# A change to a kernel

A Trainium2 kernel in raw Bass. Each change is traced through the code before it is run; then its result is given, and at the end why.

## The inputs

From the reference program:

~~~python
D_MODEL = 1024
BATCH = 1
SEQ = 1024
DEPTH = 1
EPS = 1e-6
CONV_WIDTH = 3
D_CONV = D_MODEL
GLA_HEADS = 4
GLA_DK = D_MODEL // 2
GLA_DV = D_MODEL
GLA_HEAD_DK = GLA_DK // GLA_HEADS
GLA_HEAD_DV = GLA_DV // GLA_HEADS
GLA_LOWRANK = 16
GLA_TAU = 16.0
GLA_CHUNK = 64
PEER_HEADS = 8
PEER_NKEYS = 128
PEER_EXPERTS = PEER_NKEYS ** 2
PEER_TOPK = 16
PEER_QDIM = 256
PEER_TOK_BLOCK = 128
IN_SIZES = (D_CONV, D_CONV, D_CONV,
            GLA_DK, GLA_DK, GLA_DV, GLA_DV,
            GLA_LOWRANK, GLA_LOWRANK,
            D_MODEL, D_MODEL)
IN_SPLITS = tuple(int(s) for s in np.cumsum(IN_SIZES)[:-1])
W_IN_COLS = int(sum(IN_SIZES))
kernel_name = 'hybrid_shortconv_gla_peer_encoder_block'
_drawn_inputs = setup_inputs
def setup_inputs(seed: int = 0) -> dict:
    key = jax.random.key(seed)
    ks = jax.random.split(key, 24)
    def nrm(k, shape, scale):
        return jax.random.normal(k, shape, jnp.float32) * scale
    L = DEPTH
    return {
        'x': nrm(ks[0], (BATCH, SEQ, D_MODEL), 1.0),
        'norm1_g': 1.0 + nrm(ks[1], (L, D_MODEL), 0.02),
        'w_in': nrm(ks[2], (L, D_MODEL, W_IN_COLS), D_MODEL ** -0.5),
        'conv_w': nrm(ks[3], (L, CONV_WIDTH, D_CONV), CONV_WIDTH ** -0.5),
        'conv_b': nrm(ks[4], (L, D_CONV), 0.01),
        'wa_proj': nrm(ks[5], (L, D_CONV, D_MODEL), D_CONV ** -0.5),
        'decay_up_f': nrm(ks[6], (L, GLA_LOWRANK, GLA_DK), GLA_LOWRANK ** -0.5),
        'decay_bias_f': 1.0 + nrm(ks[7], (L, GLA_DK), 0.5),
        'decay_up_b': nrm(ks[8], (L, GLA_LOWRANK, GLA_DK), GLA_LOWRANK ** -0.5),
        'decay_bias_b': 1.0 + nrm(ks[9], (L, GLA_DK), 0.5),
        'gla_norm_g': 1.0 + nrm(ks[10], (L, GLA_DV), 0.02),
        'wb_proj': nrm(ks[11], (L, GLA_DV, D_MODEL), GLA_DV ** -0.5),
        'gate_bias': nrm(ks[12], (L, 2, D_MODEL), 0.01),
        'w_out': nrm(ks[13], (L, D_MODEL, D_MODEL), D_MODEL ** -0.5),
        'norm2_g': 1.0 + nrm(ks[14], (L, D_MODEL), 0.02),
        'peer_wq': nrm(ks[15], (L, D_MODEL, PEER_HEADS * PEER_QDIM), D_MODEL ** -0.5),
        'peer_keys': nrm(ks[16], (L, PEER_HEADS, 2, PEER_NKEYS, PEER_QDIM // 2), (PEER_QDIM // 2) ** -0.5),
        'peer_u': nrm(ks[17], (L, PEER_EXPERTS, D_MODEL), D_MODEL ** -0.5),
        'peer_v': nrm(ks[18], (L, PEER_EXPERTS, D_MODEL), (PEER_HEADS * PEER_TOPK) ** -0.5),
        'final_norm_g': 1.0 + nrm(ks[19], (D_MODEL,), 0.02),
    }
def setup_inputs(seed=0):
    import zlib
    import numpy as np
    out = dict(_drawn_inputs(seed))
    spreads = {}
    factors = {'conv_b': 8.0,
     'decay_up_f': 2.949,
     'decay_up_b': 2.887,
     'gla_norm_g': 8.0,
     'gate_bias': 8.0,
     'norm2_g': 8.0,
     'final_norm_g': 2.839}
    for name, (base, spread) in spreads.items():
        noise = np.random.default_rng([zlib.crc32(name.encode()), seed]).standard_normal(out[name].shape)
        drawn = base * np.exp(spread * noise) if base else spread * noise
        out[name] = __import__('jax').numpy.asarray(drawn.astype(out[name].dtype))
    for name, factor in factors.items():
        out[name] = (out[name] * factor).astype(out[name].dtype)
    return out
~~~

## The kernel

This version passes the check below. Parts that the changes do not touch are left out, as marked.

~~~python
import numpy as np
import concourse.bass as bass
from concourse import mybir
from contextlib import ExitStack
F32 = mybir.dt.float32
F32R = mybir.dt.float32r
U32 = mybir.dt.uint32
ALU = mybir.AluOpType
ACT = mybir.ActivationFunctionType
AX = mybir.AxisListType
P = 128
T = 1024
D = 1024
NB = T // P
NC = D // P
HALF = 512
# ... lines 17 to 20 left out
CH = 64
# ... lines 22 to 26 left out
NKEYS = 128
TOPK = 16
SLOTS = PH * TOPK
RING = 8
DB = 5
DT = DB * P
GROUP = 4
# ... lines 34 to 47 left out
class Weights:
    def __init__(self, ctx, nc, sem, tag):
# ... lines 50 to 53 left out
        self.high, self.split, self.used = sem(f"w_high_{tag}"), sem(f"w_split_{tag}"), sem(f"w_used_{tag}")
def load_weights(sp, w, stream, first, count):
    for s in range(2):
        sp.dma_start(w.raw[:, s], stream[first + s]).then_inc(w.loaded[s], 16)
    with sp.Fori(1, count // 2) as i:
        for s in range(2):
            sp.wait_ge(w.split, i * 2 + s - 1)
            sp.dma_start(w.raw[:, s], stream[bass.ds(i * 2 + (first + s), 1)].rearrange("o p k m -> (o p) k m")).then_inc(w.loaded[s], 16)
# ... lines 62 to 64 left out
def split_chunk(nc, pool, C, w, s, n, loaded16):
    pool.wait_ge(w.loaded[s], loaded16)
    C.settle(pool, "pool")
# ... lines 68 to 70 left out
def split_weights(nc, pool, C, w, count):
    for s in range(2):
        split_chunk(nc, pool, C, w, s, s, 16)
    with pool.Fori(1, count // 2) as i:
        for s in range(2):
            pool.wait_ge(w.used, i * 2 + s - 1)
# ... lines 77 to 161 left out
def gla_inputs(nc, A, C, xn_hi, xn_lo, qk, v, bcum):
    with ExitStack() as ctx:
# ... lines 164 to 177 left out
        with nc.Block() as block:
# ... lines 179 to 182 left out
            def _(pool):
# ... lines 184 to 188 left out
                pool.wait_ge(w.used, n_qk - 2)
                split_chunk(nc, pool, C, w, 0, n_qk - 1, 16 * (n_qk + 1) // 2)
                pool.wait_ge(w.used, n_qk - 1)
                split_chunk(nc, pool, C, w, 1, n_qk, 16 * (n_qk + 1) // 2)
                pool.wait_ge(w.used, n_qk)
                split_chunk(nc, pool, C, w, 0, n_qk + 1, 16 * (n_qk + 3) // 2)
            @block.tensor
            def _(pe):
                pe.wait_ge(w.split, 1)
                project(nc, w, 0, xn_hi, xn_lo, ps[:, 0]).then_inc(w.used, 1)
# ... lines 199 to 207 left out
                with pe.Fori(0, NH) as h:
                    for s in range(2):
                        pe.wait_ge(w.split, h * 2 + (2 + s))
                        pe.wait_ge(out_, h * 2 + (s + 1))
                        project(nc, w, 1 - s, xn_hi, xn_lo, ps[:, s]).then_inc(w.used, 1)
                pe.wait_ge(out_, 2 * NH + 2)
                with pe.Fori(0, NH) as h:
# ... lines 215 to 227 left out
            def _(act):
                act.wait_ge(w.used, 1)
                nc.scalar.copy(z[:], ps[:, 0].rearrange("p a b -> p (a b)")).then_inc(z_out, 1)
# ... lines 231 to 234 left out
                def key_and_query(h):
                    for s in range(2):
                        act.wait_ge(w.used, h * 2 + (s + 2))
                        C.settle(act, "act")
                        nc.scalar.mul(qk[:, bass.ds(h * 2 + s, 1)].rearrange("p o t -> p (o t)"), ps[:, s].rearrange("p a b -> p (a b)"),
# ... lines 240 to 247 left out
                with act.Fori(2, NH) as h:
                    key_and_query(h)
                act.wait_ge(summed, 2 * NH)
                def values(h):
                    for g in range(4):
                        act.wait_ge(v_done, h * 4 + (g + 1))
                        C.settle(act, "act")
                        nc.scalar.copy(v[:, bass.ds(h, 1), 2 * g:2 * g + 2].rearrange("p o b e -> p (o b e)"),
                                       ps[:, g // 2, g % 2]).then_inc(v_out, 1)
                with act.Fori(0, NH - 1) as h:
                    values(h)
                    for s in (1, 0):
                        act.wait_ge(w.loaded[s], h * 16 + 16 * ((n_qk + 1) // 2 + (2 if s == 0 else 1)))
                        nc.scalar.copy(w.hi[:, s], w.raw[:, s]).then_inc(v_high, 1)
                values(NH - 1)
            @block.vector
            def _(dve):
# ... lines 265 to 279 left out
                with dve.Fori(0, NH - 1) as h:
# ... lines 281 to 283 left out
def gla(nc, A, C, qk, v, bcum):
    with ExitStack() as ctx:
# ... lines 286 to 305 left out
        def head(tile, h):
            return tile[:, bass.ds(h, 1)].rearrange("p o t -> p (o t)")
        def sums(d, h):
            return bcum[:, d, bass.ds(h, 1)].rearrange("p o t -> p (o t)")
# ... lines 310 to 314 left out
        with nc.Block() as block:
            @block.vector
            def _(dve):
# ... lines 318 to 331 left out
                with dve.Fori(0, NH) as h:
                    for d in range(2):
# ... lines 334 to 338 left out
                        for g in range(2):
# ... lines 340 to 342 left out
                            C.settle(dve, "dve")
# ... lines 344 to 369 left out
            def _(pool):
                with pool.Fori(0, NH) as h:
                    pool.wait_ge(inter, h * (2 * US))
                    C.settle(pool, "pool")
                    nc.gpsimd.tensor_copy(v_h[:], v[:, bass.ds(h, 1)].rearrange("p o b e -> p (o b) e")).then_inc(v_in, 1)
                    for d in range(2):
# ... lines 376 to 379 left out
                        C.settle(pool, "pool")
                        nc.gpsimd.tensor_tensor(chunked(k_end[:]), at(d, h, LAST[d]), chunked(sums(d, h)), ALU.subtract).then_inc(d2, 1)
                        pool.wait_ge(ex_end, n + 1)
                        C.settle(pool, "pool")
                        nc.gpsimd.tensor_tensor(k_end[:], k_end[:], head(qk, h * 2), ALU.mult).then_inc(m_end, 1)
                        pool.wait_ge(ex_dec, n + 1)
                        C.settle(pool, "pool")
                        nc.gpsimd.tensor_tensor(q_dec[:], q_dec[:], head(qk, h * 2 + 1), ALU.mult).then_inc(m_dec, 1)
            @block.scalar
            def _(act):
                with act.Fori(0, NH) as h:
                    for d in range(2):
# ... lines 392 to 399 left out
                        C.settle(act, "act")
# ... lines 401 to 403 left out
                        C.settle(act, "act")
                        nc.scalar.activation(q_dec[:], sums(d, h), ACT.Exp, scale=1.0 / TAU).then_inc(ex_dec, 1)
                        for g in range(2):
# ... lines 407 to 409 left out
                            nc.scalar.copy(k_tok[:, 4 * g:4 * g + 4], sc_ps[:, g]).then_inc(tok, 1)
# ... lines 411 to 416 left out
            def _(pe):
                with pe.Fori(0, NH) as h:
                    pe.wait_ge(v_in, h + 1)
                    for d in range(2):
# ... lines 421 to 447 left out
                        def update(i):
                            c = i if d == 0 else NCH - 1 - i
                            rows = slice((c % 2) * CH, (c % 2 + 1) * CH)
                            pe.wait_ge(s_done, n * US + max(i - 1, 0))
                            nc.tensor.matmul(u_ps[:, i % 2], k_tok[rows, c // 2], v_h[rows, c // 2], start=True, stop=True,
# ... lines 453 to 470 left out
def gla_gate(nc, A, C, xn_hi, xn_lo, o, on_hi, on_lo):
    with ExitStack() as ctx:
# ... lines 473 to 478 left out
        with nc.Block() as block:
# ... lines 480 to 486 left out
            def _(pe):
                with pe.Fori(0, NC // 2) as i:
                    for s in range(2):
                        pe.wait_ge(w.split, i * 2 + (s + 1))
                        pe.wait_ge(silu, i * 2)
                        project(nc, w, s, xn_hi, xn_lo, ps[:, s]).then_inc(w.used, 1)
            @block.scalar
            def _(act):
                with act.Fori(0, NC // 2) as i:
                    for s in range(2):
                        act.wait_ge(w.used, i * 2 + (s + 1))
                        act.wait_ge(low, i * 2)
                        nc.scalar.activation(gated[:, s], ps[:, s].rearrange("p a b -> p (a b)"), ACT.Silu).then_inc(silu, 1)
                    for s in range(2):
                        act.wait_ge(mixed, i * 2 + (s + 1))
                        C.settle(act, "act")
                        nc.scalar.copy(chunk(on_hi, i * 2 + s), gated[:, s]).then_inc(high, 1)
            @block.vector
            def _(dve):
                with dve.Fori(0, NC // 2) as i:
# ... lines 507 to 514 left out
def chunk(tile, c):
    return tile[:, bass.ds(c, 1)].rearrange("p o t -> p (o t)")
def branch(nc, A, C, tag, stream, bias, act_hi, act_lo, xn_hi, xn_lo, m, add):
    with ExitStack() as ctx:
# ... lines 519 to 526 left out
        with nc.Block() as block:
# ... lines 528 to 534 left out
            def _(pe):
                with pe.Fori(0, NC // 2) as i:
                    for s in range(2):
                        pe.wait_ge(gated, i * 2)
                        pe.wait_ge(w.split, i * 4 + (2 * s + 1))
                        project(nc, w, 0, xn_hi, xn_lo, ps[:, s, 0]).then_inc(w.used, 1)
                        pe.wait_ge(w.split, i * 4 + (2 * s + 2))
                        pe.wait_ge(product, i * 2)
                        project(nc, w, 1, act_hi, act_lo, ps[:, s, 1]).then_inc(w.used, 1)
            @block.scalar
            def _(act):
                with act.Fori(0, NC // 2) as i:
                    for s in range(2):
                        act.wait_ge(w.used, i * 4 + (2 * s + 1))
                        act.wait_ge(mixed, i * 2)
                        C.settle(act, "act")
                        nc.scalar.activation(gate[:, s], flat(ps[:, s, 0]), ACT.Sigmoid, bias=C.col(bias, i * 2 + s)).then_inc(gated, 1)
            @block.vector
            def _(dve):
                with dve.Fori(0, NC // 2) as i:
                    for s in range(2):
                        dve.wait_ge(w.used, i * 4 + (2 * s + 2))
# ... lines 557 to 563 left out
def conv(nc, A, C, xn_hi, xn_lo, y_hi, y_lo):
    with ExitStack() as ctx:
# ... lines 566 to 574 left out
        with nc.Block() as block:
# ... lines 576 to 582 left out
            def _(pe):
                with pe.Fori(0, NC // 2) as i:
                    for n in range(6):
                        pe.wait_ge(w.split, i * 6 + (n + 1))
                        pe.wait_ge((ca_out, u_done, y_done)[n % 3], i * 2 + n // 3)
                        project(nc, w, n % 2, xn_hi, xn_lo, ps[:, n % 3]).then_inc(w.used, 1)
            @block.scalar
            def _(act):
                with act.Fori(0, NC // 2) as i:
                    for s in range(2):
                        act.wait_ge(w.used, i * 6 + (3 * s + 1))
                        act.wait_ge(u_done, i * 2 + s)
                        nc.scalar.copy(ca[:], flat(ps[:, 0])).then_inc(ca_out, 1)
                        act.wait_ge(y_done, i * 2 + (s + 1))
                        C.settle(act, "act")
                        nc.scalar.copy(chunk(y_hi, i * 2 + s), y[:]).then_inc(high, 1)
            @block.vector
            def _(dve):
# ... lines 601 to 603 left out
                with dve.Fori(0, NC // 2) as i:
                    for s in range(2):
                        c = i * 2 + s
                        dve.wait_ge(w.used, i * 6 + (3 * s + 2))
# ... lines 608 to 616 left out
                        dve.wait_ge(w.used, i * 6 + (3 * s + 3))
# ... lines 618 to 632 left out
def out_project(nc, A, C, m, x2, ss):
    with ExitStack() as ctx:
# ... lines 635 to 646 left out
        with nc.Block() as block:
# ... lines 648 to 663 left out
            def _(act):
                def split_m(b):
                    if b >= 2:
                        act.wait_ge(made, b - 1)
                    nc.scalar.copy(m_hi[:, b % 2], m[:, :, b * P:(b + 1) * P]).then_inc(m_high, 1)
                split_m(0)
                split_m(1)
                for k in range(NC):
                    act.wait_ge(w_in[k % 2], 16 * (k // 2 + 1))
                    nc.scalar.copy(w_hi[:, k], raw[:, k % 2]).then_inc(w_high, 1)
# ... lines 674 to 703 left out
def norm_second(nc, A, C, ident, x2, ss, rstd, xt_hi, xt_lo):
    with ExitStack() as ctx:
# ... lines 706 to 714 left out
        with nc.Block() as block:
# ... lines 716 to 725 left out
            def _(act):
                nc.scalar.activation(root[:], ss[:], ACT.Sqrt, bias=C.eps[:, 0:1], scale=1.0 / D).then_inc(rooted, 1)
                for b in range(NB):
                    act.wait_ge(turned, b + 1)
                    nc.scalar.copy(xt_hi[b // 4][:, :, (b % 4) * P:(b % 4 + 1) * P], ps[:, b % 2]).then_inc(high, 1)
# ... lines 731 to 758 left out
def route(nc, A, C, xt_hi, xt_lo, xe_hi, xe_lo, halves, dense_gates, experts, gates):
    with ExitStack() as ctx:
# ... lines 761 to 786 left out
        STEPS = 14
        def slots(tile, n, h):
            return tile[..., 0:n, bass.ds(h * TOPK, TOPK)]
        with nc.Block() as block:
# ... lines 791 to 795 left out
            def _(pe):
                pe.wait_ge(keys_in, 16)
                with pe.Fori(0, PH) as h:
                    for s in range(2):
                        pe.wait_ge(w.split, h * 2 + (s + 1))
                        pe.wait_ge(q_out, h * 2)
                        project(nc, w, s, xt_hi, xt_lo, q_ps[:, s]).then_inc(w.used, 1)
# ... lines 803 to 810 left out
            def _(act):
                def queries(used):
                    for s in range(2):
                        act.wait_ge(w.used, used + (s + 1))
                        nc.scalar.copy(q[:, s], q_ps[:, s].rearrange("p a b -> p (a b)")).then_inc(q_out, 1)
                def head(h, more):
                    for s in range(2):
                        act.wait_ge(made, h * 2 + (s + 1))
                        act.wait_ge(searched, h + 1)
                        nc.scalar.copy(s0[:, s], s_ps[:, s]).then_inc(s_out, 1)
# ... lines 821 to 825 left out
                nc.scalar.copy(xe_hi, xt_hi[1][:, :, 0:DT - HALF])
                nc.scalar.copy(xe_lo, xt_lo[1][:, :, 0:DT - HALF])
                queries(0)
                with act.Fori(0, PH - 1) as h:
# ... lines 830 to 832 left out
            def _(dve):
                with dve.Fori(0, PH // 2) as i:
                    for p in range(2):
                        h = i * 2 + p
                        steps = [0]
                        def link(ins, h=h, steps=steps):
# ... lines 839 to 841 left out
                            C.settle(dve, "dve")
# ... lines 843 to 859 left out
                        C.settle(dve, "dve")
                        rows = lambda t: lambda c: t[:, c // NB, c % NB]
                        top16(rows(s0), rows(s1), lambda c, a: top[:, c // NB, c % NB, 8 * a:8 * a + 8],
# ... lines 863 to 866 left out
                        C.settle(dve, "dve")
# ... lines 868 to 888 left out
            def _(pool):
# ... lines 890 to 895 left out
                def decode_head(h, p):
                    steps = [0]
                    def link(ins):
                        steps[0] += 1
                        ins.then_inc(picked_steps, 1)
                        pool.wait_ge(picked_steps, h * STEPS + steps[0])
                        C.settle(pool, "pool")
                    pool.wait_ge(decode, h + 1)
                    C.settle(pool, "pool")
# ... lines 905 to 917 left out
                    assert steps[0] == STEPS, steps[0]
# ... lines 919 to 921 left out
                for s in range(2):
                    pool.wait_ge(w.used, s + 1)
                    split_chunk(nc, pool, C, w, s, 2 + s, 32)
                with pool.Fori(0, PH // 2 - 1) as i:
                    for p in range(2):
                        for s in range(2):
                            pool.wait_ge(w.used, i * 4 + (2 * p + s + 3))
# ... lines 929 to 932 left out
def gate_tables(nc, A, C, ident, halves, gates, gate_chunks):
    BATCH = 8
    SLOT = 4
    QUADS = P // 4
    ROUNDS = P // BATCH // SLOT
    with ExitStack() as ctx:
        sb = lambda n, s, d=F32: ctx.enter_context(nc.sbuf_tensor(n, s, d))
        sem = ctx.enter_context(Semaphores(nc))
        table = sb("gt_table", [P, 2, NKEYS, 64])
        cols = sb("gt_cols", [P, 3, P])
        rows = sb("gt_rows", [P, SLOT, 2, BATCH, NKEYS])
# ... lines 944 to 952 left out
        with nc.Block() as block:
            @block.gpsimd
            def _(pool):
                nc.gpsimd.iota(iota[:], [[1, NKEYS]], base=0, channel_multiplier=0, allow_small_or_imprecise_dtypes=True).then_inc(counted, 1)
                for b in range(DB):
                    with pool.Fori(0, ROUNDS) as i:
                        for p in range(SLOT - 1):
                            pool.wait_ge(equaled, i * SLOT + (b * SLOT * ROUNDS + p + 1))
                            C.settle(pool, "pool")
                            nc.gpsimd.tensor_copy(gate8[:, p], cols[:, 2, bass.ds(i * (SLOT * BATCH) + p * BATCH, BATCH)]).then_inc(copied, 1)
                            pool.wait_ge(copied, i * (SLOT - 1) + (b * (SLOT - 1) * ROUNDS + p + 1))
                            nc.gpsimd.tensor_tensor(rows[:, p, 1], rows[:, p, 1], gate8[:, p].unsqueeze(2).to_broadcast([P, BATCH, NKEYS]),
                                                    ALU.mult).then_inc(gated_pool, 1)
            @block.tensor
            def _(pe):
                for b in range(DB):
# ... lines 969 to 973 left out
                    with pe.Fori(0, ROUNDS) as i:
                        for q in range(MADE):
                            p = q * 4 // BATCH
                            if q % 2 == 0 and p < SLOT - 1:
                                pe.wait_ge(gated_pool, i * (SLOT - 1) + (b * (SLOT - 1) * ROUNDS + p + 1))
                            elif q % 2 == 0:
                                pe.wait_ge(gated_dve, i + (b * ROUNDS + 1))
                            pe.wait_ge(out_, i * MADE + (b * QUADS + q + 1))
                            for t in range(4):
                                at = q % 2 * 4 + t
                                last = nc.tensor.matmul(g_ps[:, q % BANKS, t], rows[:, p, 1, at], rows[:, p, 0, at], start=(t == 0), stop=(t == 3),
                                                        skip_group_check=True)
                            last.then_inc(made, 1)
            @block.vector
            def _(dve):
                dve.sem_inc(made, MADE)
                dve.wait_ge(counted, 1)
                for b in range(DB):
                    dve.wait_ge(turned, b + 1)
                    if b:
                        dve.wait_ge(gated_pool, b * (SLOT - 1) * ROUNDS)
                    nc.vector.tensor_copy(cols[:], t_ps[:, 0:3]).then_inc(cols_out, 1)
                    dve.wait_ge(cols_out, b + 1)
                    C.settle(dve, "dve")
                    with dve.Fori(0, ROUNDS) as i:
                        for p in range(SLOT):
                            tokens = bass.ds(i * (SLOT * BATCH) + p * BATCH, BATCH)
                            dve.wait_ge(made, i * MADE + (b * QUADS + (p + 1) * BATCH // 4))
                            nc.vector.tensor_tensor(rows[:, p], iota[:].unsqueeze(1).unsqueeze(1).to_broadcast([P, 2, BATCH, NKEYS]),
                                                    cols[:, 0:2, tokens].unsqueeze(3).to_broadcast([P, 2, BATCH, NKEYS]), ALU.is_equal).then_inc(equaled, 1)
                        dve.wait_ge(equaled, i * SLOT + (b * SLOT * ROUNDS + SLOT))
                        nc.vector.tensor_tensor(rows[:, p, 1], rows[:, p, 1], cols[:, 2, tokens].unsqueeze(2).to_broadcast([P, BATCH, NKEYS]),
                                                ALU.mult).then_inc(gated_dve, 1)
            @block.scalar
            def _(act):
                act.sem_inc(out_, BANKS)
                for b in range(DB):
                    for n in range(2):
                        if b:
                            act.wait_ge(stored[n], 16 * b)
                        with act.Fori(0, QUADS // 2 // BANKS) as i:
                            for p in range(BANKS):
                                act.wait_ge(made, i * BANKS + (b * QUADS + n * QUADS // 2 + p + 1 + MADE))
                                C.settle(act, "act")
                                nc.scalar.copy(table[:, n, :, bass.ds((i * BANKS + p) * 4, 4)].rearrange("p k t -> p t k"), g_ps[:, p]).then_inc(out_, 1)
            @block.sync
            def _(sp):
                for b in range(DB):
                    for n in range(2):
                        sp.wait_ge(out_, b * QUADS + (n + 1) * QUADS // 2 + BANKS)
                        sp.dma_start(gate_chunks[:, :, b * P + n * 64:b * P + (n + 1) * 64].rearrange("a i t -> i a t"), table[:, n]).then_inc(stored[n], 16)
                for n in range(2):
                    sp.wait_ge(stored[n], 16 * DB)
def peer(nc, A, C, x2, rstd, xd_hi, xd_lo, experts, gates, gate_chunks):
    GROUPS = NKEYS // GROUP
    SIZES = (24, 24, 24, 24, 32)
    GU = max(SIZES)
    STEPS = len(SIZES)
    REST = GROUPS - (NB - DB) * 2 * STEPS
    assert REST >= 0 and sum(SIZES) == SLOTS and not any(n % RING for n in SIZES) and len(set(SIZES[:-1])) == 1 and STEPS % 2 == 1
    TURNS = DB * 2
    BANKS = 4
    with ExitStack() as ctx:
        sb = lambda n, s, d=F32: ctx.enter_context(nc.sbuf_tensor(n, s, d))
        sem = ctx.enter_context(Semaphores(nc))
        u_raw = sb("pe_u_raw", [P, 2, NC, P])
        u_hi, u_lo = sb("pe_u_hi", [P, 2, NC, P], F32R), sb("pe_u_lo", [P, 2, NC, P], F32R)
        v_raw = sb("pe_v_raw", [P, 2, D])
        v_hi, v_lo = sb("pe_v_hi", [P, GROUP, D], F32R), sb("pe_v_lo", [P, GROUP, D], F32R)
        g_in = sb("pe_g_in", [P, 2, DT])
        a = sb("pe_a", [P, DT])
        a_hi, a_lo = sb("pe_a_hi", [P, GROUP, DT], F32R), sb("pe_a_lo", [P, GROUP, DT], F32R)
        ring = sb("pe_ring", [P, RING, D])
        xt = sb("pe_xt", [P, D])
        acc = xt
        g2 = sb("pe_g2", [P, D])
        index = sb("pe_index", [P, 3, GU], U32)
        hidden = sb("pe_hidden", [P, 3, GU])
        weight = sb("pe_weight", [P, SLOTS])
        h_ps = ctx.enter_context(nc.psum_tensor("pe_h_ps", [P, 2, 2, HALF], F32))
        o_ps = ctx.enter_context(nc.psum_tensor("pe_o_ps", [P, BANKS, HALF], F32))
        ring_in = [sem(f"pe_ring_in{s}") for s in range(RING)]
        u_in, v_in, gate_in = ([sem(f"pe_{n}_in{s}") for s in range(2)] for n in ("u", "v", "g"))
        (rows_in, used, indexed, gelued, xt_ready, weighed, zeroed, summed, u_high, u_split, v_high, v_split,
# ... lines 1058 to 1063 stand in the diff
                for p in range(2):
                    body(i * 2 + p, SIZES[0], p)
            body(STEPS - 1, SIZES[-1], 2)
        def row_of(table, c):
            return table[bass.ds(c, 1)].rearrange("o p k -> (o p) k")
        with nc.Block() as block:
            @block.sync
            def _(sp):
                sp.dma_start(g2[:], A["norm2_g"].to_broadcast([P, D])).then_inc(rows_in, 16)
                ut, vt = A["peer_ut"].rearrange("c p k m -> c p (k m)"), A["peer_v"].rearrange("(c p) d -> c p d", p=P)
                def load_u(p, row):
                    sp.dma_start(u_raw[:, p].rearrange("p k m -> p (k m)"), row).then_inc(u_in[p], 16)
                def load_gate_and_v(p, c):
                    sp.dma_start(g_in[:, p], row_of(gate_chunks, c)).then_inc(gate_in[p], 16)
                    sp.dma_start(v_raw[:, p], row_of(vt, c)).then_inc(v_in[p], 16)
                for p in range(2):
                    load_u(p, ut[p])
                for p in range(2):
                    load_gate_and_v(p, p)
                for p in range(2):
                    sp.wait_ge(u_split, p + 1)
                    load_u(p, ut[2 + p])
                with sp.Fori(0, NKEYS // 2 - 2) as i:
                    for p in range(2):
                        sp.wait_ge(a_split, i * 2 + (p + 1))
                        sp.wait_ge(v_split, i * 2 + (p + 1))
                        load_gate_and_v(p, i * 2 + (p + 2))
                        sp.wait_ge(u_split, i * 2 + (p + 3))
                        load_u(p, row_of(ut, i * 2 + (p + 4)))
                for p in range(2):
                    sp.wait_ge(a_split, NKEYS - 3 + p)
                    sp.wait_ge(v_split, NKEYS - 3 + p)
                    load_gate_and_v(p, NKEYS - 2 + p)
                    sp.wait_ge(u_split, NKEYS - 1 + p)
                    load_u(p, ut[p])
            @block.gpsimd
            def _(pool):
# ... lines 1101 to 1126 stand in the diff
                    act.wait_ge(u_in[s], in16)
                    nc.scalar.copy(u_hi[:, s], u_raw[:, s]).then_inc(u_high, 1)
                act.sem_inc(gelued, 2)
                act.wait_ge(used, CREDIT)
                u_high_part(0, 16)
                u_high_part(1, 16)
                def dense(g, between=None):
                    for j in range(GROUP):
# ... lines 1135 to 1142 stand in the diff
                        act.wait_ge(gated, c + 1)
                        nc.scalar.copy(a_hi[:, j], g_in[:, j % 2]).then_inc(a_high, 1)
                        if j == GROUP // 2 and between:
                            between()
                def indices(b, side, k, size, place):
                    act.wait_ge(used, b * (2 * SLOTS) + side * SLOTS + k * SIZES[0] + (CREDIT - SIZES[0]))
                    C.settle(act, "act")
                    nc.scalar.copy(index[:, place, 0:size], experts[:, bass.ds(b, 1), bass.ds(k * SIZES[0], size)]
                                   .rearrange("q o k -> q (o k)")).then_inc(indexed, 1)
                def gelu_rows(b, k):
                    size, first, place = SIZES[k], k * SIZES[0], k % 2 if k < STEPS - 1 else 2
                    act.wait_ge(used, b * (2 * SLOTS) + (first + size + CREDIT))
                    nc.scalar.activation(weight[:, first:first + size], hidden[:, place, 0:size], ACT.Gelu).then_inc(gelued, 1)
                with act.Fori(0, NB - DB) as b:
                    for k, size in enumerate(SIZES):
                        indices(b, 0, k, size, k % 2 if k < STEPS - 1 else 2)
                        dense(b * (2 * STEPS) + k, (lambda b=b, k=k: gelu_rows(b, k - 1)) if k else None)
                    for k, size in enumerate(SIZES):
                        indices(b, 1, k, size, k % 2 if k < STEPS - 1 else 2)
                        if k == 0:
                            gelu_rows(b, STEPS - 1)
                        dense(b * (2 * STEPS) + (STEPS + k))
                with act.Fori(GROUPS - REST, GROUPS) as g:
                    dense(g)
            @block.tensor
            def _(pe):
                def hidden_of(g, j):
                    pe.wait_ge(u_split, g * GROUP + (j + 1))
                    if j >= 2:
                        pe.wait_ge(act_done, g * GROUP + (j - 1))
                    for k in range(NC):
                        for i, (u, x) in enumerate(((u_hi, xd_hi), (u_hi, xd_lo), (u_lo, xd_hi))):
                            for n in range(2):
                                last = nc.tensor.matmul(h_ps[:, j % 2, n, 0:DT // 2], u[:, j % 2, k], x[:, k, n * DT // 2:(n + 1) * DT // 2], start=(k == 0 and i == 0),
                                                        stop=(k == NC - 1 and i == 2))
                    last.then_inc(h_done, 1)
                def out_of(g):
                    pe.wait_ge(v_split, g * GROUP + GROUP)
                    pe.wait_ge(a_split, g * GROUP + GROUP)
                    for n in range(TURNS):
                        tb, half = n // 2, n % 2
                        before = max(m for m in range(-TURNS, n) if m % TURNS % BANKS == n % BANKS)
                        pe.wait_ge(added, g * TURNS + (before + 1 + BANKS))
                        for j in range(GROUP):
                            for i, (x, v) in enumerate(((a_hi, v_hi), (a_hi, v_lo), (a_lo, v_hi))):
                                last = nc.tensor.matmul(o_ps[:, n % BANKS], x[:, j, tb * P:(tb + 1) * P], v[:, j, half * HALF:(half + 1) * HALF],
                                                        start=(j == 0 and i == 0), stop=(j == GROUP - 1 and i == 2))
                        last.then_inc(o_done, 1)
                hidden_of(0, 0)
                hidden_of(0, 1)
                with pe.Fori(0, GROUPS - 1) as g:
                    for j in range(2, GROUP + 2):
                        hidden_of(g, j)
                    out_of(g)
                hidden_of(GROUPS - 1, 2)
                hidden_of(GROUPS - 1, 3)
                out_of(GROUPS - 1)
            @block.vector
            def _(dve):
                nc.vector.memset(weight[:], 0.0).then_inc(used, CREDIT)
                dve.sem_inc(added, BANKS)
                dve.wait_ge(rows_in, 16)
                def dense_v(g, j):
                    dve.wait_ge(v_high, g * GROUP + (j + 1))
                    nc.vector.tensor_tensor(v_lo[:, j], v_raw[:, j % 2], v_hi[:, j].bitcast(F32), ALU.subtract).then_inc(v_split, 1)
                def dense_gate(g, j):
                    c = g * GROUP + j
                    dve.wait_ge(gate_in[j % 2], g * (GROUP // 2 * 16) + (16 * (j // 2 + 1)))
                    dve.wait_ge(act_done, c + 1)
                    nc.vector.tensor_tensor(g_in[:, j % 2], a[:], g_in[:, j % 2], ALU.mult).then_inc(gated, 1)
                def dense_low(g, j):
                    dve.wait_ge(a_high, g * GROUP + (j + 1))
                    nc.vector.tensor_tensor(a_lo[:, j], g_in[:, j % 2], a_hi[:, j].bitcast(F32), ALU.subtract).then_inc(a_split, 1)
                def dense_add(g, n):
                    place = x2[:, n // 2, (n % 2) * HALF:(n % 2 + 1) * HALF]
                    dve.wait_ge(o_done, g * TURNS + (n + 1))
                    nc.vector.tensor_tensor(place, o_ps[:, n % BANKS], place, ALU.add).then_inc(added, 1)
                def group(g, size, gathered):
                    dense = [step for j in range(GROUP) for step in ((dense_gate, dense_v, j), (dense_low, None, j))]
                    dense += [(dense_add, None, n) for n in range(TURNS)]
                    for at, (first, second, j) in enumerate(dense):
                        for n in range(at * size // len(dense), (at + 1) * size // len(dense)):
                            gathered(n)
                        first(g, j)
                        if second:
                            second(g, j)
                with dve.Fori(0, NB - DB) as b:
                    row = x2[:, bass.ds(b + DB, 1)].rearrange("p o d -> p (o d)")
                    dve.wait_ge(summed, b)
                    nc.vector.scalar_tensor_tensor(out=xt[:], in0=row, scalar=rstd[:, bass.ds(b + DB, 1)], in1=g2[:], op0=ALU.mult, op1=ALU.mult).then_inc(xt_ready, 1)
                    dve.wait_ge(xt_ready, b + 1)
                    C.settle(dve, "dve")
                    def dots(k, size, place, b=b):
                        rows = b * (2 * SLOTS // RING * 16) + k * (SIZES[0] // RING * 16)
                        dve.wait_ge(gelued, b * STEPS + (k + 1))
                        def dot(n):
                            dve.wait_ge(ring_in[n % RING], rows + (n // RING + 1) * 16)
                            nc.vector.tensor_tensor_reduce(out=ring[:, n % RING], in0=ring[:, n % RING], in1=xt[:], scale=1.0, scalar=0.0, op0=ALU.mult,
                                                           op1=ALU.add, accum_out=hidden[:, place, n:n + 1]).then_inc(used, 1)
                        group(b * (2 * STEPS) + k, size, dot)
                    steps_of(dve.Fori, dots)
                    dve.wait_ge(gelued, b * STEPS + (STEPS + 2))
                    nc.vector.memset(acc[:], 0.0).then_inc(zeroed, 1)
                    nc.vector.tensor_tensor(weight[:], weight[:], gates[:, bass.ds(b, 1)].rearrange("p o k -> p (o k)"), ALU.mult).then_inc(weighed, 1)
                    dve.wait_ge(weighed, b + 1)
                    dve.wait_ge(zeroed, b + 1)
                    C.settle(dve, "dve")
                    def sums(k, size, place, b=b):
                        rows = b * (2 * SLOTS // RING * 16) + (SLOTS // RING * 16) + k * (SIZES[0] // RING * 16)
                        def add(n):
                            dve.wait_ge(ring_in[n % RING], rows + (n // RING + 1) * 16)
                            dve.wait_ge(used, b * (2 * SLOTS) + SLOTS + k * SIZES[0] + (CREDIT + n - 1))
                            into = acc[:] if n % 2 else row
                            nc.vector.scalar_tensor_tensor(out=into, in0=ring[:, n % RING], scalar=weight[:, bass.ds(k * SIZES[0] + n, 1)] if place < 2
                                                           else weight[:, k * SIZES[0] + n:k * SIZES[0] + n + 1],
                                                           in1=into, op0=ALU.mult, op1=ALU.add).then_inc(used, 1)
                        group(b * (2 * STEPS) + STEPS + k, size, add)
                    steps_of(dve.Fori, sums)
                    dve.wait_ge(used, (b + 1) * (2 * SLOTS) + CREDIT)
                    nc.vector.tensor_tensor(row, row, acc[:], ALU.add).then_inc(summed, 1)
                with dve.Fori(GROUPS - REST, GROUPS) as g:
# ... lines 1264 to 1298 left out
        C = Consts(ctx, nc)
# ... lines 1300 to 1378 left out
class Consts:
# ... lines 1380 to 1391 left out
    def settle(self, engine, name):
        engine.sem_inc(self.passed[name], 1)
    def col(self, first, c):
        return self.cols[:, bass.ds(c + first, 1)]
# ... lines 1396 to 1399 left out
~~~

## The check

Each version is built for the chip and then run in the instruction-level simulator with its race detector on. The run must end, and the outputs must be finite and agree with the reference within bounds. A version can fail by a data race, a semaphore race, a deadlock, NaN or inf, wrong values, a read of memory that it has not written, or a refusal by the build. The simulator fills memory that was never written with NaN and refuses most reads of bytes that still belong to an earlier tile.

## Change 1, to the kernel above

~~~diff
--- before.py
+++ after.py
@@ -1058,6 +1058,7 @@
          h_done, act_done, gated, a_high, a_split, o_done, added) = (sem(f"pe_{n}") for n in (
              "rows_in", "used", "indexed", "gelued", "xt_ready", "weighed", "zeroed", "summed", "u_high", "u_split", "v_high",
              "v_split", "h_done", "act_done", "gated", "a_high", "a_split", "o_done", "added"))
+        POOL_LOWS = ((0.42, 2), (0.59, 3), (0.80, 4), (0.88, 5))
         CREDIT = GU
         def steps_of(loop, body):
             with loop(0, STEPS // 2) as i:
@@ -1101,26 +1102,28 @@
                 def u_low(s, c):
                     pool.wait_ge(u_high, c + 1)
                     nc.gpsimd.tensor_tensor(u_lo[:, s], u_raw[:, s], u_hi[:, s].bitcast(F32), ALU.subtract).then_inc(u_split, 1)
-                u_low(0, 0)
-                u_low(1, 1)
+                for c in range(4):
+                    u_low(c % 2, c)
                 with pool.Fori(0, NB - DB) as b:
                     for side, table in enumerate((A["peer_u"], A["peer_v"])):
                         def step(k, size, place, b=b, side=side, table=table):
                             g = b * (2 * STEPS) + side * STEPS + k
                             rows = b * (2 * SLOTS) + side * SLOTS + k * SIZES[0]
                             pool.wait_ge(indexed, g + 1)
-                            for j in range(GROUP + 1):
-                                for n in range(j * size // 8, (j + 1) * size // 8 if j < GROUP else size):
-                                    pool.wait_ge(used, rows + (n + 1 + CREDIT - RING))
-                                    C.settle(pool, "pool")
-                                    nc.gpsimd.indirect_dma_start(ring[:, n % RING], None, table,
-                                                                 bass.IndirectOffsetOnAxis(index[:, place, n:n + 1], 0)).then_inc(ring_in[n % RING], 16)
-                                if j < GROUP:
-                                    u_low(j % 2, g * GROUP + (j + 2))
+                            for n in range(size):
+                                for share, j in POOL_LOWS:
+                                    if n == int(size * share):
+                                        u_low(j % 2, g * GROUP + (j + 2))
+                                pool.wait_ge(used, rows + (n + 1 + CREDIT - RING))
+                                C.settle(pool, "pool")
+                                nc.gpsimd.indirect_dma_start(ring[:, n % RING], None, table,
+                                                             bass.IndirectOffsetOnAxis(index[:, place, n:n + 1], 0)).then_inc(ring_in[n % RING], 16)
                         steps_of(pool.Fori, step)
-                with pool.Fori(GROUPS - REST, GROUPS) as g:
-                    for j in range(GROUP):
+                with pool.Fori(GROUPS - REST, GROUPS - 1) as g:
+                    for share, j in POOL_LOWS:
                         u_low(j % 2, g * GROUP + (j + 2))
+                for j in (2, 3):
+                    u_low(j % 2, (GROUPS - 1) * GROUP + (j + 2))
             @block.scalar
             def _(act):
                 def u_high_part(s, in16):
@@ -1135,8 +1138,11 @@
                         c = g * GROUP + j
                         act.wait_ge(h_done, c + 1)
                         nc.scalar.activation(a[:].rearrange("p (n t) -> p n t", n=2), h_ps[:, j % 2, :, 0:DT // 2], ACT.Gelu).then_inc(act_done, 1)
-                        act.wait_ge(u_in[j % 2], g * (GROUP // 2 * 16) + (16 * (j // 2 + 2)))
-                        nc.scalar.copy(u_hi[:, j % 2], u_raw[:, j % 2]).then_inc(u_high, 1)
+                        for n in {0: (0, 1), 1: ()}.get(j, (j,)):
+                            act.wait_ge(u_in[n % 2], g * (GROUP // 2 * 16) + (16 * (n // 2 + 2)))
+                            if n > j:
+                                act.wait_ge(h_done, c + 2)
+                            nc.scalar.copy(u_hi[:, n % 2], u_raw[:, n % 2]).then_inc(u_high, 1)
                         act.wait_ge(v_in[j % 2], g * (GROUP // 2 * 16) + (16 * (j // 2 + 1)))
                         act.wait_ge(o_done, g * TURNS)
                         nc.scalar.copy(v_hi[:, j], v_raw[:, j % 2]).then_inc(v_high, 1)
~~~

### Trace

1. The hunks in order.
 - `POOL_LOWS`: a Python table of (share, j) pairs with j = 2..5. No buffer.
 - Pool prologue: `u_low` for chunks 0..3 instead of 0 and 1. Touches `u_lo`, `u_raw`, `u_hi`, `u_high`, `u_split`.
 - Pool `step`: the four `u_low` calls move to n = int(size * share), and chunk numbers become g*4+4 .. g*4+7 instead of g*4+2 .. g*4+5.
 - Pool tail: the REST loop stops one group earlier, then two `u_low` calls follow.
 - Scalar `dense`: at j=0 both `u_hi[:, 0]` and `u_hi[:, 1]` are made; at j=1 neither; j=2 and 3 as before. A new wait on `h_done` at c+2.

2. Constants. GROUP=4, NKEYS=128, so GROUPS=32; SLOTS = 128 (the assert has `sum(SIZES) == SLOTS`), CREDIT=32, STEPS=5. NB-DB=3, so 30 groups ride with gathers and REST=2.
 Do the `u_split` totals still match? Before: 2+32*4=130. After: 4 + 30*4 + 4 (g=30) + 2 (g=31, c=128, 129) = 130. Scalar makes 2 + 32*4 = 130 `u_high` increments, and SP makes 2+2+124+2=130 loads. The totals agree.

3. Scalar overwriting `u_hi[:, 1]` early: can PE still be reading it? In `dense(g)` with n=1 the chunk written is g*4+3 and the previous occupant is g*4+1. `act.wait_ge(h_done, c + 2)` with c=g*4 waits for g*4+2 finished chunks, which includes g*4+1. PE matmuls complete in program order, as the Trainium skill's TensorE page states, and the increment hangs on the last one. Pool's earlier read of that slot is covered too: PE waited on its `u_split`, and SP's reload waits on it before `u_in` can rise. This closes at the new `h_done` wait.

4. `u_lo` overwritten by Pool: `u_low` for chunk c waits `u_high` c+1, and that copy followed `h_done` of chunk c-2, the slot's previous occupant. In the tail, c=128 and 129 follow `dense(31)` n=2 and n=3, which wait for chunks 126 and 127. No overlap arises.

5. Startup. Pool's `u_low(0, 2)` needs `u_high` 3, from `dense(0)` j=0, before any gather is issued. Does Scalar reach it? `indices(0,0,0,...)` waits `used` at 32-24=8, and `used` starts at 32. `h_done` 1 needs `u_split` 1, given by c=0. `u_in[0]` at 32 needs SP's reload after `u_split` 1. For n=1, `h_done` 2 needs `u_split` 2 and `hidden_of(0, 1)`, which has no `act_done` wait. So `u_high` reaches 4 and Pool leaves the prologue.

6. A normal step: size 24, places n = 10, 14, 19, 21. What does each `u_high` wait require?
 After `dense(g)` finishes, `u_high` = 2+4(g+1) = 4g+6. Pool's j=2 needs 4g+5, and j=3 needs 4g+6: both come from `dense(g)`. Pool's j=4 needs 4g+7, and j=5 needs 4g+8: these come from `dense(g+1)`, n=0 and n=1. So Pool, with the last gathers of step g still to issue, now waits for Scalar to enter the next group.

7. Does that close for step g=0 (b=0, side 0, k=0)? At n=10, ten gathers are issued. Scalar's `dense(0)` j=2 needs `gated` for j=0 and 1; in `group` the second gate is item 2, preceded by dots up to 3*24//18=4. It is reachable, so c=4 passes. At n=14, `dense(0)` j=3 needs the gate of j=2, item 4, with dots below 6. It passes.
 At n=19, nineteen gathers are issued. Scalar must finish `dense(0)`, needing gate 3 at item 6 (9 dots), then pass `indices` for k=1: `used` at 24+8=32, already met. Then `dense(1)` j=0 needs `h_done` 5 (chunk 4 split at n=10), and `u_in[0]` at 64 needs SP past `a_split` 3. For n=1, `h_done` 6 needs chunk 5, split at n=14, and `u_in[1]` needs `a_split` 4, item 7, with 10 dots. All are available, so this step closes.

8. Middle step, k=1, adds `between`: `gelu_rows(b, 0)` at j=2 waits `used` for all 24 dots of step 0. Pool has issued all of step 0 when it is in step 1, and `hidden_of(0, 4)` and `hidden_of(0, 5)`, which PE runs before `out_of(0)`, have their splits for chunks 4 and 5. It closes. Steps k=2 and 3 follow the same pattern.

9. Last step of side 0: k=4, g=4, size 32, place 2, rows=96. Places: int(13.44)=13, int(18.88)=18, int(25.6)=25, int(28.16)=28. Pool at n=25 has issued gathers 0..24 and calls `u_low(4 % 2, 16 + 6)`, c=22, which waits `u_high` >= 23. After `dense(4)` Scalar has given 2+4*5 = 22. The 23rd is the n=0 copy of `dense(5)`.

10. What stands before `dense(5)` on Scalar? The side-1 loop at k=0: `indices(b, 1, 0, ...)` waits `used` at 128+8=136, that is 104 finished dots, or 8 of step 4. That is reachable with 25 issued. Next comes `if k == 0: gelu_rows(b, STEPS - 1)`, which waits `used` at first + size + CREDIT = 96+32+32 = 160, that is all 128 dots of side 0. Only after it is `dense(b * (2 * STEPS) + (STEPS + k))`, group 5.

11. Can `used` reach 160 without Pool? Each dot adds one, after `dve.wait_ge(ring_in[n % RING], ...)`. Dot 25 waits `ring_in[1]` at 64, whose increment belongs to gather 25, the instruction Pool issues after `u_low` for c=22. With b=0 the most that can be reached is 32+96+25 = 153. Vector's only other printed increment of `used` before this point is the initial CREDIT, already counted; the side-1 `add` increments come later in Vector's own order.

12. Could the wait be satisfied another way? `u_high` is raised only by Scalar's two copies, in `u_high_part` (twice) and in `dense`. Scalar's instruction stream is in order, so it cannot reach `dense(5)` while its wait on `used` is unmet. The cycle is: Pool at `u_high` 23, Scalar at `used` 160, Vector at `ring_in[1]` 64, which needs Pool's gather 25. Before the change, step 4's largest chunk was 21, needing `u_high` 22, which `dense(4)` itself gives, and the gathers never waited on `dense(5)`.

13. Remaining places. The end of side 1 enters the next b with only `indices` before `dense`, needing 8 of its last 32 rows, so it has no such full drain. The REST tail carries no gathers. Operands keep their engines and dtypes, and no buffer is added.

14. Weighing: the early copies in `u_hi` and `u_lo` are ordered, the counts agree, and startup and the 24-row steps run. The cycle at b=0, step 4, n=25 does not depend on timing and is met in the first pass over the token blocks. The forecast is a hang, with Pool, Scalar and Vector waiting on each other.

Verdict before the run: it deadlocks (chance of passing: 3 in 100).

### Result

The version deadlocked.

~~~text
DeadlockException: Deadlock detected!
simulate(): machine quiescent with 9 timeline(s) still parked — deadlock:
  Core 0: PL waits for ACT, ACT waits for DVE, DVE waits for PL.
  The program has branches, so an instruction said to be still to come may never run.
  Core 0: PL is stuck at I-7794 (TensorTensor, kernel.py:1104): pe_u_high (Sem126) is 22 and must be >= 23. ACT I-8556 (TensorCopy, kernel.py:1145) adds 1 on each pass of its loop, and ACT is stuck in that loop at I-8900; 43 more instructions would add to it.
  Core 0: ACT is stuck at I-8900 (Activation, kernel.py:1161): pe_used (Sem119) is 153 and must be >= 160. DVE I-12137 (ISA, kernel.py:1246) adds 1 on each pass of its loop, and DVE is stuck in that loop at I-10472; 159 more instructions would add to it.
  Core 0: DVE is stuck at I-10472 (CustomDveAnt, kernel.py:1246): pe_ring_in1 (Sem105) is 240 and must be >= 256. PL I-7225 (DMACopy, kernel.py:1119) adds 16 on each pass of its loop, and PL is stuck in that loop at I-7794; 19 more instructions would add to it.
  Core 0: PE is stuck at I-9391 (RegisterAlu, just before kernel.py:1182): pe_u_split (Sem127) is 22 and must be >= 23. PL I-7287 (TensorTensor, kernel.py:1104) adds 1 on each pass of its loop, and PL is stuck in that loop at I-7794; 29 mo
~~~

## Trying a fix

Steps 9 to 12 found it: `pe_u_high` 22 of 23, `pe_used` 153 of 160, `pe_ring_in1` 240 of 256; PE's cut line follows. Scalar must make both early copies before the Gelu drain, yet run that Gelu before its `gated` wait. Moving it inside `dense` keeps the new schedule.

~~~diff
--- before.py
+++ after.py
@@ -1134,5 +1134,5 @@
                 u_high_part(0, 16)
                 u_high_part(1, 16)
-                def dense(g, between=None):
+                def dense(g, between=None, first=None):
                     for j in range(GROUP):
                         c = g * GROUP + j
@@ -1144,4 +1144,6 @@
                                 act.wait_ge(h_done, c + 2)
                             nc.scalar.copy(u_hi[:, n % 2], u_raw[:, n % 2]).then_inc(u_high, 1)
+                        if j == 0 and first:
+                            first()
                         act.wait_ge(v_in[j % 2], g * (GROUP // 2 * 16) + (16 * (j // 2 + 1)))
                         act.wait_ge(o_done, g * TURNS)
@@ -1166,7 +1168,5 @@
                     for k, size in enumerate(SIZES):
                         indices(b, 1, k, size, k % 2 if k < STEPS - 1 else 2)
-                        if k == 0:
-                            gelu_rows(b, STEPS - 1)
-                        dense(b * (2 * STEPS) + (STEPS + k))
+                        dense(b * (2 * STEPS) + (STEPS + k), first=(lambda b=b: gelu_rows(b, STEPS - 1)) if k == 0 else None)
                 with act.Fori(GROUPS - REST, GROUPS) as g:
                     dense(g)
~~~

Group 5's two copies need chunks 20 and 21, split at places 13 and 18, and `a_split` 20, reached after 14 dots. `u_high` then reaches 24, Pool issues gathers 25 to 31, and the Gelu releases Vector before Scalar waits on `gated`. Counts and buffers stay the same. The risk is an ordering fault that the hang hid; the slot chains printed for `u_hi`, `u_lo` and `a` hold, so a pass is likely. Chance of passing: 88 in 100.

The patched version passed the check.

The pass confirms that the patch cures the fault and that the check finds no second fault behind it (the patched version was not run on a chip). No part of the change is given up. The last Gelu of side 0 now waits for group 5's two copies, and so for `h_done` 22 and their loads. Another place to mend is Pool, which could split chunks 22 and 23 after step 4's last gather (not run).

## Why change 1 failed

Each engine's waits are met in its own instruction order, and that comes from the code. An engine may wait for a later group between two gathers only if the supplier reaches that group without the gathers still to come. Before the change, step 4's largest chunk was 21, whose copy `dense(4)` itself gives. A chip would hang too (not run): the Trainium skill's page on debugging hangs names unsatisfiable semaphore waits as a cause.

The trace in hindsight. The forecast of a hang was right, and by the true cause. Steps 9 and 10 decided it.

Step 11 has one wrong number: "Dot 25 waits `ring_in[1]` at 64". With rows = 4*(24//8*16) = 192 the wait is for 192+64 = 256. Step 12 repeats it in "Vector at `ring_in[1]` 64". The gather named, 25, is right, so the cycle stands.

The failing run got through startup and the four 24-row steps of side 0, as steps 5 to 8 expected. It did not reach what step 13 covers, the end of side 1 and the tail. The patched version ran through both and passed.

To carry over. When work one engine does between its gathers is moved a group ahead, check at every step boundary whether the engine feeding it must first pass a wait that needs any gather still to come at that place, above all at the last step of a side.
